# A change to a kernel

A Trainium2 kernel in Tile. Each change is traced through the code before it is run; then its result is given, and at the end why.

## The inputs

From the reference program:

~~~python
D_MODEL = 1024
BATCH = 1
SEQ = 1024
DEPTH = 1
CHUNK = 64
N_MIXERS = 2
HEAD_DIM = 64
N_HEADS = D_MODEL // HEAD_DIM
Q_BLOCK = 128
FOX_IN = 4 * D_MODEL + N_HEADS
D_FF = -(-8 * D_MODEL // (3 * 256)) * 256
DECAY_LORA = 64
AAA_LORA = 64
GATE_LORA = 128
N_FOX = (DEPTH + N_MIXERS - 1) // N_MIXERS
N_RWKV = DEPTH // N_MIXERS
DEEPNORM_ALPHA = (2 * DEPTH) ** 0.25
DEEPNORM_BETA = (8 * DEPTH) ** -0.25
LN_EPS = 1e-5
QK_EPS = 1e-6
GN_EPS = HEAD_DIM * 1e-5
FORGET_BIAS_INIT = 2.0
kernel_name = "fox_rwkv7_deepnorm_adaln_trunk"
_drawn_inputs = setup_inputs
def setup_inputs(seed: int = 0) -> dict:
    key = jax.random.key(seed)
    ks = iter(jax.random.split(key, 40))
    f32 = jnp.float32
    nrm = lambda shape, s: jax.random.normal(next(ks), shape, f32) * s
    D = D_MODEL
    fan = D ** -0.5
    fox_col_scale = jnp.ones((FOX_IN,), f32).at[2 * D:3 * D].set(DEEPNORM_BETA)
    rkv_scale = jnp.array([1.0, 1.0, DEEPNORM_BETA], f32).reshape(1, 3, 1, 1)
    return {
        "x": nrm((BATCH, SEQ, D), 1.0),
        "c": nrm((BATCH, D), 1.0),
        "ada_w": nrm((DEPTH, D, 6 * D), 0.5 * fan),
        "ada_b": nrm((DEPTH, 6 * D), 0.02),
        "ln_g": 1.0 + nrm((DEPTH, 2, D), 0.02),
        "ln_b": nrm((DEPTH, 2, D), 0.02),
        "ffn_w_in": nrm((DEPTH, D, 2 * D_FF), fan),
        "ffn_w_out": nrm((DEPTH, D_FF, D), D_FF ** -0.5 * DEEPNORM_BETA),
        "fox_w_in": nrm((N_FOX, D, FOX_IN), fan) * fox_col_scale,
        "fox_b_f": FORGET_BIAS_INIT + nrm((N_FOX, N_HEADS), 0.1),
        "fox_q_g": 1.0 + nrm((N_FOX, HEAD_DIM), 0.02),
        "fox_k_g": 1.0 + nrm((N_FOX, HEAD_DIM), 0.02),
        "fox_w_o": nrm((N_FOX, D, D), fan * DEEPNORM_BETA),
        "rwkv_mu": jax.random.uniform(next(ks), (N_RWKV, 6, D), f32, 0.0, 1.0),
        "rwkv_w_rkv": nrm((N_RWKV, 3, D, D), fan) * rkv_scale,
        "rwkv_w0": nrm((N_RWKV, D), 0.5),
        "rwkv_w1": nrm((N_RWKV, D, DECAY_LORA), fan),
        "rwkv_w2": nrm((N_RWKV, DECAY_LORA, D), 0.1 * DECAY_LORA ** -0.5),
        "rwkv_a0": nrm((N_RWKV, D), 0.1),
        "rwkv_a1": nrm((N_RWKV, D, AAA_LORA), fan),
        "rwkv_a2": nrm((N_RWKV, AAA_LORA, D), 0.1 * AAA_LORA ** -0.5),
        "rwkv_g1": nrm((N_RWKV, D, GATE_LORA), fan),
        "rwkv_g2": nrm((N_RWKV, GATE_LORA, D), GATE_LORA ** -0.5),
        "rwkv_k_k": 0.85 + nrm((N_RWKV, D), 0.05),
        "rwkv_k_a": 1.0 + nrm((N_RWKV, D), 0.05),
        "rwkv_r_k": nrm((N_RWKV, N_HEADS, HEAD_DIM), 0.1),
        "rwkv_lnx_g": 1.0 + nrm((N_RWKV, D), 0.02),
        "rwkv_lnx_b": nrm((N_RWKV, D), 0.02),
        "rwkv_w_o": nrm((N_RWKV, D, D), fan * DEEPNORM_BETA),
    }
def setup_inputs(seed=0):
    import zlib
    import numpy as np
    out = dict(_drawn_inputs(seed))
    spreads = {}
    factors = {'ada_b': 6.923, 'fox_b_f': 64.0, 'fox_q_g': 54.23, 'fox_k_g': 57.667}
    for name, (base, spread) in spreads.items():
        noise = np.random.default_rng([zlib.crc32(name.encode()), seed]).standard_normal(out[name].shape)
        drawn = base * np.exp(spread * noise) if base else spread * noise
        out[name] = __import__('jax').numpy.asarray(drawn.astype(out[name].dtype))
    for name, factor in factors.items():
        out[name] = (out[name] * factor).astype(out[name].dtype)
    return out
~~~

## The kernel

This version passes the check below.

~~~python
from contextlib import ExitStack
import concourse.bass as bass
import concourse.tile as tile
from concourse import mybir
from concourse.masks import make_identity
from concourse._compat import with_exitstack
F32 = mybir.dt.float32
F32R = mybir.dt.float32r
BF16 = mybir.dt.bfloat16
AF = mybir.ActivationFunctionType
ALU = mybir.AluOpType
AX = mybir.AxisListType
PSUM = bass.MemoryType.PSUM
P = 128
T = 1024
D = 1024
H = 16
HD = 64
DFF = 2816
KT = D // P
TT = T // P
NP = H // 2
ALPHA = 2.0 ** 0.25
LN_EPS = 1e-5
QK_EPS = 1e-6
NEG = -1.0e30
HALVES = (1, 0)
LAG = 2
GC = (1, 0, 3, 2, 1, 3, 2, 1, 2, 2, 5, 2)
def f32(ap):
    return ap.bitcast(F32)
def move(nc, dst, src):
    (nc.sync).dma_start(dst.bitcast(F32), src.bitcast(F32))
@with_exitstack
def fox_trunk_kernel(
    ctx: ExitStack,
    tc: tile.TileContext,
    x: bass.AP,
    c: bass.AP,
    ada_w: bass.AP,
    ada_b: bass.AP,
    ln_g: bass.AP,
    ln_b: bass.AP,
    ffn_w_in: bass.AP,
    ffn_w_out: bass.AP,
    fox_w_in: bass.AP,
    fox_b_f: bass.AP,
    fox_q_g: bass.AP,
    fox_k_g: bass.AP,
    fox_w_o: bass.AP,
    out: bass.AP,
):
    nc = tc.nc
    x2 = x[0]
    adaw = ada_w[0]
    win = fox_w_in[0]
    wo = fox_w_o[0]
    fwi = ffn_w_in[0]
    fwo = ffn_w_out[0]
    out2 = out[0]
    const = ctx.enter_context(tc.tile_pool(name="const", bufs=1))
    ident = const.tile([P, P], F32, name="ident")
    make_identity(nc, ident)
    identb = const.tile([P, P], BF16, name="identb")
    nc.vector.tensor_copy(identb, ident)
    maskb = const.tile([P, P], BF16, name="maskb")
    nc.gpsimd.memset(maskb, 0.0)
    nc.gpsimd.affine_select(
        out=maskb, in_=maskb, compare_op=ALU.is_ge, fill=NEG, base=0,
        pattern=[[-1, P]], channel_multiplier=1,
    )
    ones = const.tile([P, P], F32, name="ones")
    nc.vector.memset(ones, 1.0)
    nhalf = const.tile([P, 16], F32, name="nhalf")
    nc.vector.memset(nhalf, -0.5)
    psS = ctx.enter_context(tc.tile_pool(name="psS", bufs=1, space=PSUM, reuse_waits="tile"))
    ps_cm = tc.tile_pool(name="ps", bufs=1, space=PSUM, reuse_waits="tile")
    ps = ps_cm.__enter__()
    def bankS(name):
        return psS.tile([P, 2, 512], F32, name=name, tag="S", bufs=2)
    def bank(tag, name):
        return ps.tile([P, 512], F32, name=name, tag=tag, bufs=3 if tag == "T" else 1)
    dram = ctx.enter_context(tc.tile_pool(name="dram", bufs=1, space=bass.MemoryType.DRAM))
    nc.scalar.preload_act_table_set("natural_log_exp_and_others")
    pro_cm = tc.tile_pool(name="pro", bufs=1, side="right", reuse_waits="tile")
    pro = pro_cm.__enter__()
    rows_c = pro.tile([KT, P], F32, name="rows_c")
    nc.sync.dma_start(rows_c, c.rearrange("o (k p) -> (o k) p", p=P))
    rows_a = pro.tile([6 * KT, P], F32, name="rows_a")
    nc.sync.dma_start(rows_a, ada_b.rearrange("o (k p) -> (o k) p", p=P))
    tp = bank("T", "tp_c")
    nc.tensor.transpose(tp[:, 0:KT], rows_c, ident[:KT, :KT])
    craw = const.tile([P, KT], F32, name="craw")
    nc.vector.tensor_copy(craw, tp[:, 0:KT])
    cden = const.tile([P, KT], F32, name="cden")
    nc.scalar.activation(cden, craw, AF.Exp, scale=-1.0)
    nc.vector.tensor_scalar(cden, cden, 1.0, None, op0=ALU.add)
    nc.vector.reciprocal(cden, cden)
    ccol = const.tile([P, KT], F32, name="ccol")
    nc.vector.tensor_tensor(ccol, craw, cden, ALU.mult)
    tp = bank("T", "tp_ab")
    nc.tensor.transpose(tp[:, 0:48], rows_a, ident[:48, :48])
    bcol = const.tile([P, 48], F32, name="bcol")
    nc.vector.tensor_copy(bcol, tp[:, 0:48])
    sh1 = const.tile([P, KT], F32, name="sh1")
    sc1 = const.tile([P, KT], F32, name="sc1")
    gate1b = const.tile([P, D], F32, name="gate1b")
    gate2b = const.tile([P, D], F32, name="gate2b")
    colA = const.tile([P, KT], F32, name="colA")
    colB = const.tile([P, KT], F32, name="colB")
    hTp = ctx.enter_context(tc.tile_pool(name="hT", bufs=1, reuse_waits="tile"))
    hTh, hTl = [None, None], [None, None]
    for th in (1, 0):
        hTh[th] = hTp.tile([P, KT, 512], F32R, name=f"hTh{th}", tag=f"h{th}")
        hTl[th] = hTp.tile([P, KT, 512], F32R, name=f"hTl{th}", tag=f"l{th}")
    qs = [dram.tile([2, P, T], F32R, name=f"qs{p}") for p in range(NP)]
    ks = [dram.tile([2, P, T], F32R, name=f"ks{p}") for p in range(NP)]
    vs = [dram.tile([8, T, P], F32R, name=f"vs{i}") for i in range(2)]
    fq = dram.tile([H, 4, T], F32R, name="fq")
    fk = dram.tile([H, 4, T], F32R, name="fk")
    rs_d = [[dram.tile([8, P], F32, name=f"rsd{p}_{hf}") for hf in range(2)] for p in range(NP)]
    wt_cm = tc.tile_pool(name="wt", bufs=1, reuse_waits="tile")
    wt = wt_cm.__enter__()
    def split_w(src_ap, shape, raw_tag, tag, name, pool, raw_bufs, bufs, eng=None):
        raw = pool.tile(shape, F32, name=f"{name}r", tag=raw_tag, bufs=raw_bufs)
        nc.sync.dma_start(raw, src_ap)
        hi = pool.tile(shape, F32R, name=f"{name}h", tag=tag + "h", bufs=bufs)
        lo = pool.tile(shape, F32R, name=f"{name}l", tag=tag + "l", bufs=bufs)
        nc.scalar.copy(hi, raw)
        (eng or nc.vector).tensor_tensor(lo, raw, f32(hi), ALU.subtract)
        return hi, lo
    def load_chunk(col, name, pool_from=4):
        r = []
        for k2 in range(KT // 2):
            src = win[k2 * 256:(k2 + 1) * 256, col:col + 512].rearrange("(k p) e -> p k e", p=P)
            r.append(split_w(src, [P, 2, 512], "wr", "w", f"{name}_{k2}", wt, 3, 6,
                             nc.gpsimd if k2 >= pool_from else nc.vector))
        return r
    def mm3(acc, k, kn, lh, ll, rh, rl):
        nc.tensor.matmul(acc, lh, rh, start=(k == 0), stop=False)
        nc.tensor.matmul(acc, lh, rl, start=False, stop=False)
        nc.tensor.matmul(acc, ll, rh, start=False, stop=(k == kn - 1))
    def proj_mm(acc, tt, kt, w):
        th, o = divmod(tt, 4)
        wh, wl = w[kt // 2]
        mm3(acc, kt, KT, hTh[th][:, kt, o * P:(o + 1) * P], hTl[th][:, kt, o * P:(o + 1) * P],
            wh[:, kt % 2, :], wl[:, kt % 2, :])
    accS = [bankS("acc0_0"), bankS("acc0_1")]
    accs = [accS[0][:, 0, :], accS[0][:, 1, :], accS[1][:, 0, :], accS[1][:, 1, :]]
    accs += [bank("O", "acc0_4"), bank("T", "acc0_5")]
    w0, xks = [], {}
    def pro_ada(kt):
        aw = pro.tile([P, KT, 2, P], F32, name=f"aw{kt}", tag="aw", bufs=4)
        for n in range(2):
            nc.sync.dma_start(
                aw[:, :, n, :],
                adaw[:, n * D + kt * P:n * D + (kt + 1) * P].rearrange("(k p) m -> p k m", p=P),
            )
        xk = pro.tile([P, TT, P], F32, name=f"xk{kt}", tag="xk", bufs=4)
        nc.sync.dma_start(xk, x2[:, kt * P:(kt + 1) * P].rearrange("(t p) m -> p t m", p=P))
        xks[kt] = xk
        aa = pro.tile([P, 2, 2, P], F32, name=f"aa{kt}", tag="aa", bufs=2)
        for k in range(KT):
            a = aa[:, k % 2]
            if k < 2:
                nc.vector.tensor_scalar(a, aw[:, k], ccol[:, k:k + 1], None, op0=ALU.mult)
            else:
                nc.vector.scalar_tensor_tensor(a, aw[:, k], ccol[:, k:k + 1], a, op0=ALU.mult, op1=ALU.add)
        nc.vector.tensor_tensor(aa[:, 0], aa[:, 0], aa[:, 1], ALU.add)
        mp = bank("T", f"mp{kt}")
        for n in range(2):
            nc.tensor.matmul(mp[:, n:n + 1], aa[:, 0, n, :], ones[:, 0:1], start=True, stop=True)
        nc.vector.tensor_scalar(sh1[:, kt:kt + 1], mp[:, 0:1], bcol[:, kt:kt + 1], None, op0=ALU.add)
        nc.vector.tensor_scalar(sc1[:, kt:kt + 1], mp[:, 1:2], 1.0, bcol[:, 8 + kt:9 + kt],
                                op0=ALU.add, op1=ALU.add)
        if kt % 2 == 0:
            src = win[kt * P:(kt + 2) * P, 0:512].rearrange("(k p) e -> p k e", p=P)
            w0.append(split_w(src, [P, 2, 512], "wr", "w", f"q0_{kt // 2}", wt, 3, 6))
    pro_ada(0)
    pro_ada(1)
    for kt in range(KT):
        xk = xks[kt]
        if kt + 2 < KT:
            pro_ada(kt + 2)
        for th in range(2):
            xt = bank("T", f"xt{kt}_{th}")
            for i in range(4):
                nc.tensor.transpose(xt[:, i * P:(i + 1) * P], xk[:, th * 4 + i, :], ident)
            nc.scalar.activation(hTh[th][:, kt, :], xt, AF.Identity,
                                 scale=sc1[:, kt:kt + 1], bias=sh1[:, kt:kt + 1])
            h32 = pro.tile([P, 512], F32, name=f"h32_{kt}_{th}", tag="h32", bufs=3)
            nc.scalar.activation(h32, xt, AF.Identity,
                                 scale=sc1[:, kt:kt + 1], bias=sh1[:, kt:kt + 1])
            nc.gpsimd.tensor_tensor(hTl[th][:, kt, :], h32, f32(hTh[th][:, kt, :]), ALU.subtract)
        wh, wl = w0[kt // 2]
        for part in range(2):
            for tt, a in enumerate(accs):
                th, o = divmod(tt, 4)
                cs = slice(o * P, (o + 1) * P)
                if part == 0:
                    nc.tensor.matmul(a, hTh[th][:, kt, cs], wh[:, kt % 2, :], start=(kt == 0), stop=False)
                    nc.tensor.matmul(a, hTh[th][:, kt, cs], wl[:, kt % 2, :], start=False, stop=False)
                else:
                    nc.tensor.matmul(a, hTl[th][:, kt, cs], wh[:, kt % 2, :], start=False, stop=(kt == KT - 1))
    pro_cm.__exit__(None, None, None)
    ld0_cm = tc.tile_pool(name="ld0", bufs=1, side="right", reuse_waits="tile")
    ld = [ld0_cm.__enter__()]
    pv_cm = tc.tile_pool(name="pv", bufs=1, side="right", reuse_waits="tile")
    pv = pv_cm.__enter__()
    pw_cm = tc.tile_pool(name="pw", bufs=1, side="right", reuse_waits="tile")
    pw = pw_cm.__enter__()
    gcol = pw.tile([P, 2], F32, name="gcol")
    for i, g in enumerate((fox_q_g, fox_k_g)):
        for r in range(2):
            nc.sync.dma_start(gcol[r * HD:(r + 1) * HD, i:i + 1], g.rearrange("o d -> d o"))
    nc.vector.tensor_scalar(gcol[:, 0:1], gcol[:, 0:1], HD ** -0.5, None, op0=ALU.mult)
    bf = pw.tile([H, 1], F32, name="bf")
    nc.sync.dma_start(bf, fox_b_f.rearrange("o h -> h o"))
    xh = {}
    def qk_norm(acc, tt, nm):
        sq = pw.tile([P, 8, HD], F32, name=f"sq{nm}{tt}", tag="sq", bufs=2)
        a3 = acc.rearrange("p (h d) -> p h d", d=HD)
        nc.scalar.activation(sq, a3, AF.Square)
        ms = pw.tile([P, 8], F32, name=f"ms{nm}{tt}", tag="ms", bufs=2)
        nc.vector.tensor_reduce(ms, sq, axis=AX.X, op=ALU.add)
        nc.vector.tensor_scalar(ms, ms, 1.0 / HD, QK_EPS, op0=ALU.mult, op1=ALU.add)
        ri = pw.tile([P, 8], F32, name=f"ri{nm}{tt}", tag="ri", bufs=2)
        nc.gpsimd.tensor_tensor(ri, ms, nhalf[:, 0:8], ALU.pow)
        qn = pw.tile([P, 8, HD], F32, name=f"qn{nm}{tt}", tag="qn", bufs=7)
        nc.vector.tensor_tensor(qn, a3, ri.unsqueeze(2).to_broadcast([P, 8, HD]), ALU.mult)
        xh[nm, tt] = qn
    def qk_store(nm, ci, th):
        gi, dst = (0, qs) if nm[0] == "q" else (1, ks)
        g = gcol[:, gi:gi + 1]
        for p2 in range(2):
            st = bankS(f"st{nm}{th}{p2}")
            for i in range(4):
                qn = xh[nm, th * 4 + i].rearrange("p h d -> p (h d)")
                for k in range(2):
                    pr = p2 * 2 + k
                    nc.tensor.transpose(st[:, k, i * P:(i + 1) * P], qn[:, pr * P:(pr + 1) * P], ident)
            hi = pw.tile([P, 2, 512], F32R, name=f"qh{nm}{th}{p2}", tag="qth", bufs=1)
            lo = pw.tile([P, 2, 512], F32R, name=f"ql{nm}{th}{p2}", tag="qtl", bufs=1)
            nc.scalar.activation(hi, st, AF.Copy, scale=g)
            nc.vector.scalar_tensor_tensor(lo, st, g, f32(hi), op0=ALU.mult, op1=ALU.subtract)
            for k in range(2):
                d = dst[ci * 4 + p2 * 2 + k]
                for part, tl in ((0, hi), (1, lo)):
                    move(nc, d[part, :, th * 512:(th + 1) * 512], tl[:, k, :])
    def v_store(acc, tt, ci):
        vt = pv.tile([P, 4, 4, HD], F32R, name=f"vt{ci}{tt}", tag="vt", bufs=2)
        a4 = acc.rearrange("p (a b d) -> p a b d", b=2, d=HD)
        nc.scalar.copy(vt[:, :, 0::3, :], a4)
        nc.vector.tensor_tensor(vt[:, :, 1:3, :], a4, f32(vt[:, :, 0::3, :]), ALU.subtract)
        move(
            nc, vs[ci][:, tt * P:(tt + 1) * P, :].rearrange("h p e -> p h e"),
            vt.rearrange("p a b d -> p (a b d)").rearrange("p (h e) -> p h e", e=P),
        )
    def forget():
        wfr = pw.tile([P, KT, H], F32, name="wfr")
        nc.sync.dma_start(wfr, win[:, 3 * D:3 * D + H].rearrange("(k p) h -> p k h", p=P))
        wf = pw.tile([P, KT, 48], F32R, name="wf")
        nc.vector.memset(f32(wf), 0.0)
        nc.scalar.copy(wf[:, :, 0:H], wfr)
        nc.vector.tensor_tensor(wf[:, :, 32:48], wfr, f32(wf[:, :, 0:H]), ALU.subtract)
        onesr = pw.tile([H, 512], F32R, name="onesr")
        nc.vector.tensor_scalar(onesr, ones[:H, 0:1].to_broadcast([H, 512]), 1.0, None, op0=ALU.mult)
        prev = []
        def half(th):
            a = bank("T", f"fa{th}")
            for kt in range(KT):
                nc.tensor.matmul(a[:48, :], wf[:, kt, :], hTh[th][:, kt, :], start=(kt == 0), stop=False)
                nc.tensor.matmul(a[:48, :], wf[:, kt, :], hTl[th][:, kt, :], start=False, stop=(kt == KT - 1))
            def tl(nm, dt=F32):
                return pw.tile([H, 512], dt, name=f"{nm}{th}", tag=nm, bufs=1)
            t0 = tl("f0")
            nc.scalar.copy(t0, a[32:48, :])
            z = tl("f1")
            nc.vector.scalar_tensor_tensor(z, a[:H, :], bf[:, 0:1], t0, op0=ALU.add, op1=ALU.add)
            az = tl("f2")
            nc.vector.scalar_tensor_tensor(az, z, -1.0, z, op0=ALU.mult, op1=ALU.max)
            e = tl("f0")
            nc.scalar.activation(e, az, AF.Exp, scale=-1.0)
            w = tl("f2")
            nc.vector.tensor_scalar(w, e, 1.0, None, op0=ALU.add)
            lw = tl("f3")
            nc.scalar.activation(lw, w, AF.Ln)
            d = tl("f4")
            nc.vector.scalar_tensor_tensor(d, w, 1.0, e, op0=ALU.subtract, op1=ALU.subtract)
            nc.vector.reciprocal(w, w)
            nc.vector.tensor_tensor(d, d, w, ALU.mult)
            nc.vector.tensor_tensor(d, d, lw, ALU.subtract)
            lf = tl("f3")
            nc.vector.scalar_tensor_tensor(lf, z, 0.0, d, op0=ALU.min, op1=ALU.add)
            F = pw.tile([H, 512], F32, name=f"F{th}", tag=f"F{th}")
            nc.vector.tensor_tensor_scan(F, ones[:H, 0:1].to_broadcast([H, 512]), lf,
                                         prev[0][:, 511:512] if prev else 0.0, op0=ALU.mult, op1=ALU.add)
            prev.append(F)
            if th:
                warm = pw.tile([H, 1], F32, name="warm")
                nc.scalar.activation(warm, F[:, 511:512], AF.Tanh)
            Fh, Fl = tl("f0", F32R), tl("f2", F32R)
            nc.scalar.copy(Fh, F)
            nc.vector.tensor_tensor(Fl, F, f32(Fh), ALU.subtract)
            nh, nl = tl("f4", F32R), tl("f1", F32R)
            nc.vector.tensor_scalar(nh, f32(Fh), -1.0, None, op0=ALU.mult)
            nc.vector.tensor_scalar(nl, f32(Fl), -1.0, None, op0=ALU.mult)
            cs = slice(th * 512, (th + 1) * 512)
            for r in range(2):
                move(nc, fq[:, r, cs], onesr)
                move(nc, fk[:, 2 + r, cs], onesr)
            move(nc, fq[:, 2, cs], Fh)
            move(nc, fq[:, 3, cs], Fl)
            move(nc, fk[:, 0, cs], nh)
            move(nc, fk[:, 1, cs], nl)
        return half
    def out_bank(tt, name):
        return bank("O" if tt % 4 == 3 else "T", name)
    def chunk(kind, nm, ci, w, pre=(), side=None):
        for tt in range(TT):
            if tt < len(pre):
                acc = pre[tt]
            else:
                acc = out_bank(tt, f"{nm}acc{tt}")
                for kt in range(KT):
                    proj_mm(acc, tt, kt, w)
            if kind == "v":
                v_store(acc, tt, ci)
            else:
                qk_norm(acc, tt, nm)
            for f in later.pop(0, []):
                f()
            if side and tt in side:
                side[tt]()
            if kind == "qk" and tt % 4 == 3:
                later.setdefault(3 if tt < len(pre) else 2, []).append(lambda th=tt // 4: qk_store(nm, ci, th))
            for k in sorted(later):
                later.setdefault(k - 1, []).extend(later.pop(k))
    later = {}
    cols = {n: pw.tile([P, KT], F32, name=f"c{n}") for n in (3, 4)}
    def ada_piece(n, half):
        col = n * D + half * 512
        acc = pw.tile([P, 512], F32, name=f"ar{n}{half}", tag="ar", bufs=2)
        for k2 in range(KT // 2):
            raw = pw.tile([P, 2, 512], F32, name=f"aw2_{n}{half}{k2}", tag="aw2", bufs=2)
            nc.sync.dma_start(raw, adaw[k2 * 256:(k2 + 1) * 256, col:col + 512]
                              .rearrange("(k p) e -> p k e", p=P))
            for k in range(2):
                kk = k2 * 2 + k
                if kk == 0:
                    nc.vector.tensor_scalar(acc, raw[:, k], ccol[:, 0:1], None, op0=ALU.mult)
                else:
                    nc.vector.scalar_tensor_tensor(acc, raw[:, k], ccol[:, kk:kk + 1], acc,
                                                   op0=ALU.mult, op1=ALU.add)
        def finish():
            b = bank("T", f"arp{n}{half}")
            if n in (2, 5):
                dst = gate1b if n == 2 else gate2b
                abr = pw.tile([P, 512], F32, name=f"abr{n}{half}", tag="F1")
                nc.sync.dma_start(abr, ada_b[:, col:col + 512].to_broadcast([P, 512]))
                nc.tensor.matmul(b, ones, acc, start=True, stop=True)
                nc.vector.tensor_tensor(dst[:, half * 512:(half + 1) * 512], b, abr, ALU.add)
            else:
                for i in range(4):
                    nc.tensor.matmul(b[:, i:i + 1], acc[:, i * P:(i + 1) * P], ones[:, 0:1],
                                     start=True, stop=True)
                nc.vector.tensor_tensor(cols[n][:, half * 4:half * 4 + 4], b[:, 0:4],
                                        bcol[:, n * 8 + half * 4:n * 8 + half * 4 + 4], ALU.add)
        later.setdefault(3, []).append(finish)
    def ln1_cols():
        rows_l = pw.tile([2 * KT, P], F32, name="rows_l")
        nc.sync.dma_start(rows_l[0:8, :], ln_g[0, 0:1].rearrange("o (k p) -> (o k) p", p=P))
        nc.sync.dma_start(rows_l[8:16, :], ln_b[0, 0:1].rearrange("o (k p) -> (o k) p", p=P))
        b = bank("T", "lnp")
        nc.tensor.transpose(b[:, 0:16], rows_l, ident[:16, :16])
        nc.vector.tensor_scalar(cols[4], cols[4], 1.0, None, op0=ALU.add)
        nc.vector.tensor_tensor(colA, b[:, 0:8], cols[4], ALU.mult)
        nc.vector.tensor_tensor(colB, b[:, 8:16], cols[4], ALU.mult)
        nc.vector.tensor_tensor(colB, colB, cols[3], ALU.add)
    def piece(n, half):
        return lambda: ada_piece(n, half)
    def load(h):
        pr, s = divmod(h, 2)
        pool = ld[s]
        qa = pool.tile([P, T], F32R, name=f"qa{h}", tag="qa")
        ka = pool.tile([P, T], F32R, name=f"ka{h}", tag="ka")
        qb = pool.tile([68, T], F32R, name=f"qb{h}", tag="qb")
        kb = pool.tile([68, T], F32R, name=f"kb{h}", tag="kb")
        va = pool.tile([P, TT, P], F32R, name=f"va{h}", tag="va")
        rows = slice(s * HD, (s + 1) * HD)
        for r in range(2):
            move(nc, qa[r * HD:(r + 1) * HD, :], qs[pr][r, rows, :])
            move(nc, ka[r * HD:(r + 1) * HD, :], ks[pr][0, rows, :])
        move(nc, qb[0:HD, :], qs[pr][0, rows, :])
        move(nc, qb[HD:68, :], fq[h])
        move(nc, kb[0:HD, :], ks[pr][1, rows, :])
        move(nc, kb[HD:68, :], fk[h])
        move(nc, va, vs[h // 8][h % 8].rearrange("(k p) e -> p k e", p=P))
        return qa, qb, ka, kb, va
    gws = {}
    def gate_raw(pr):
        raw = ld[0].tile([P, KT, P], F32, name=f"wor{pr}", tag="owr", bufs=1)
        nc.sync.dma_start(raw, win[:, 3 * D + H + pr * P:3 * D + H + (pr + 1) * P]
                          .rearrange("(k p) e -> p k e", p=P))
        gws[pr] = [raw]
    wk0 = load_chunk(D, "k0", 1)
    chunk("qk", "q0", 0, w0, accs)
    wv0 = load_chunk(2 * D, "v0")
    chunk("qk", "k0", 0, wk0)
    wq1 = load_chunk(512, "q1")
    fh = forget()
    chunk("v", "v0", 0, wv0, side={1: piece(2, 0), 3: lambda: fh(0), 4: piece(2, 1), 6: lambda: fh(1)})
    wk1 = load_chunk(D + 512, "k1")
    chunk("qk", "q1", 1, wq1, side={1: piece(3, 0), 5: piece(3, 1)})
    wv1 = load_chunk(2 * D + 512, "v1")
    chunk("qk", "k1", 1, wk1, side={1: piece(4, 0), 5: piece(4, 1)})
    first = load(0)
    gate_raw(0)
    chunk("v", "v1", 1, wv1, side={0: piece(5, 0), 2: piece(5, 1), 5: ln1_cols})
    for k in sorted(later):
        for f in later.pop(k):
            f()
    pw_cm.__exit__(None, None, None)
    pv_cm.__exit__(None, None, None)
    wt_cm.__exit__(None, None, None)
    y_cm = tc.tile_pool(name="yp", bufs=1, side="right", reuse_waits="tile")
    yp = y_cm.__enter__()
    y32 = yp.tile([P, NP, T], F32, name="y32")
    at_cms = []
    def right(name):
        cm = tc.tile_pool(name=name, bufs=1, side="right", reuse_waits="tile")
        at_cms.append(cm)
        return cm.__enter__()
    a_o, ld1, a_p, a_t, at = [right(f"at_{n}") for n in "olptx"]
    ld.append(ld1)
    def scores(h, tl, lcs, probs):
        qa, qb, ka, kb, _ = tl
        s = h % 2
        def product(j, o, c0, w):
            q = slice(j * P, (j + 1) * P)
            nc.tensor.matmul(o, qa[:, q], ka[:, c0:c0 + w], start=True, stop=False)
            nc.tensor.matmul(o, qb[:, q], kb[:, c0:c0 + w], start=False, stop=True)
        def softmax(j, view, diag, pv, axis):
            hf, jj = divmod(j, 4)
            nc.vector.tensor_tensor(diag, diag, maskb, ALU.add)
            nm = at.tile([P, 1], F32, name=f"nm{h}_{j}", tag="nm", bufs=8)
            nc.vector.tensor_reduce(nm, view, axis=axis, op=ALU.max, negate=True)
            nc.scalar.activation(pv, view, AF.Exp, bias=nm, accum_out=lcs[hf][:, s * 4 + jj:s * 4 + jj + 1])
        for j in (4, 5, 6, 7):
            w = (j + 1) * P // 2
            st = bankS(f"s{h}_{j}")
            pt = a_p.tile([P, 2 * w], F32, name=f"p{h}_{j}", tag=f"p{j}", bufs=2)
            probs[j] = pt
            product(j, st[:, 0, 0:w], 0, w)
            yield
            product(j, st[:, 1, 0:w], w, w)
            softmax(j, st[:, :, 0:w], st[:, 1, w - P:w], pt.rearrange("p (a b) -> p a b", a=2), AX.XY)
            yield
        for j in (0, 2):
            st = bankS(f"s{h}_{j}")
            pt = a_p.tile([P, (2 * j + 3) * P], F32, name=f"p{h}_{j}", tag=f"p{j}", bufs=2)
            for i in range(2):
                probs[j + i] = pt[:, i * (j + 1) * P:]
                product(j + i, st[:, i, 0:(j + i + 1) * P], 0, (j + i + 1) * P)
                if i == 0:
                    yield
            for i in range(2):
                L = (j + i + 1) * P
                softmax(j + i, st[:, i, 0:L], st[:, i, L - P:L], probs[j + i][:, 0:L], AX.X)
            yield
    def values(h, tl, probs):
        va = tl[4]
        s = h % 2
        os_ = {}
        def product(hf, kbk, c0, ph, pl):
            nkb = 4 * (hf + 1)
            if kbk == 0:
                os_[hf] = bank("O", f"o{h}_{hf}")
            o = os_[hf]
            nc.tensor.matmul(o[:, c0:], va[:, kbk, :], ph[:, c0:], start=(kbk == 0), stop=False)
            nc.tensor.matmul(o[:, c0:], va[:, kbk, :], pl[:, c0:], start=False, stop=(kbk == nkb - 1))
            if kbk == nkb - 1:
                mine = slice(s * HD, (s + 1) * HD)
                other = slice((1 - s) * HD, (2 - s) * HD)
                tmp = at.tile([P, 512], F32, name=f"yt{h}_{hf}", tag="yt", bufs=1)
                nc.scalar.copy(tmp[mine, :], o[other, :])
                nc.vector.tensor_tensor(y32[mine, h // 2, hf * 512:(hf + 1) * 512], o[mine, :], tmp[mine, :],
                                        ALU.add)
                if s:
                    gate(h // 2, hf)
        for hf in HALVES:
            for kbk in range(4 * (hf + 1)):
                j0 = max(kbk - 4 * hf, 0)
                tb = bank("T", f"t{h}_{hf}_{kbk}")
                for jj in range(j0, 4):
                    nc.tensor.transpose(tb[:, jj * P:(jj + 1) * P],
                                        probs[hf * 4 + jj][:, kbk * P:(kbk + 1) * P], ident)
                c0 = j0 * P
                ph = a_t.tile([P, 512], F32R, name=f"ph{h}_{hf}_{kbk}", tag="ph", bufs=4)
                pl = a_t.tile([P, 512], F32R, name=f"pl{h}_{hf}_{kbk}", tag="pl", bufs=4)
                nc.scalar.copy(ph[:, c0:], tb[:, c0:])
                nc.vector.tensor_tensor(pl[:, c0:], tb[:, c0:], f32(ph[:, c0:]), ALU.subtract)
                while wait and len(wait) >= LAG + (wait[0][1][1] == 0):
                    f, a = wait.pop(0)
                    f(*a)
                wait.append((product, (hf, kbk, c0, ph, pl)))
                yield
    def gate_weights(pr, part):
        raw = gws[pr][0][:, part * 4:part * 4 + 4, :]
        wh = a_o.tile([P, 4, P], F32R, name=f"woh{pr}{part}", tag=f"owh{part}", bufs=1)
        wl = a_o.tile([P, 4, P], F32R, name=f"wol{pr}{part}", tag=f"owl{part}", bufs=1)
        nc.scalar.copy(wh, raw)
        nc.vector.tensor_tensor(wl, raw, f32(wh), ALU.subtract)
        gws[pr].append((wh, wl))
    def gates():
        gate_weights(0, 0)
        for pr in range(NP):
            gate_weights(pr, 1)
            for hf in HALVES:
                a = bank("T", f"og{pr}_{hf}")
                for kt in range(KT):
                    if hf == HB and kt == 5 and pr + 1 < NP:
                        gate_raw(pr + 1)
                        gate_weights(pr + 1, 0)
                    wh, wl = gws[pr][1 + kt // 4]
                    for n, (l, r) in enumerate(((wh, hTh), (wl, hTh), (wh, hTl))):
                        nc.tensor.matmul(a, l[:, kt % 4, :], r[hf][:, kt, :], start=(kt == 0 and n == 0),
                                         stop=(kt == KT - 1 and n == 2))
                        if kt == KT - 1 and n == 2:
                            sg = at.tile([P, 512], F32, name=f"sg{pr}_{hf}", tag="sg", bufs=2)
                            nc.scalar.activation(sg, a, AF.Tanh, scale=0.5)
                            nc.gpsimd.tensor_scalar(sg, sg, 0.5, 0.5, op0=ALU.mult, op1=ALU.add)
                            sgs[pr, hf] = sg
                        yield
    def inverse_sums(pr, hf, lc):
        rc = at.tile([P, 8], F32, name=f"rc{pr}_{hf}", tag="rc", bufs=2)
        nc.vector.reciprocal(rc, lc)
        tb = bank("T", f"rt{pr}_{hf}")
        nc.tensor.transpose(tb[:8, 0:P], rc, ident)
        rr = at.tile([8, P], F32, name=f"rr{pr}_{hf}", tag="rr", bufs=2)
        nc.vector.tensor_copy(rr, tb[:8, 0:P])
        nc.sync.dma_start(rs_d[pr][hf], rr)
        lb = at.tile([P, 512], F32, name=f"lb{pr}_{hf}", tag="lb", bufs=2)
        rsrc = rs_d[pr][hf].rearrange("(s j) p -> s (j p)", s=2)
        for s in range(2):
            nc.sync.dma_start(lb[s * HD:(s + 1) * HD, :], rsrc[s:s + 1, :].to_broadcast([HD, 512]))
        return lb
    def gate(pr, hf):
        lbs = state[pr][1]
        nc.gpsimd.tensor_tensor(lbs[hf], lbs[hf], sgs[pr, hf], ALU.mult)
        y = y32[:, pr, hf * 512:(hf + 1) * 512]
        nc.gpsimd.tensor_tensor(y, y, lbs[hf], ALU.mult)
    h2h, h2l = [None, None], [None, None]
    HA, HB = HALVES
    def open_h2(hf, pool, tags):
        h2h[hf] = pool.tile([P, KT, 512], F32R, name=f"h2h{hf}", tag=tags[0])
        h2l[hf] = pool.tile([P, KT, 512], F32R, name=f"h2l{hf}", tag=tags[1])
    def wo_weights(hf, cc, raws):
        cs = slice(cc * 256, (cc + 1) * 256)
        w = []
        for k4 in range(2):
            nm = f"wo{hf}{cc}{k4}"
            pool, tag, n = raws[k4]
            raw = pool.tile([P, 4, 256], F32, name=f"{nm}r", tag=tag, bufs=n)
            nc.sync.dma_start(raw, wo[k4 * 512:(k4 + 1) * 512, cs].rearrange("(k p) e -> p k e", p=P))
            if cc % 2 == 0:
                wh, wl = [ld[0].tile([P, 4, 256], F32R, name=nm + n, tag=("qa", "ka", "qb", "kb")[k4 * 2 + i])
                          for i, n in enumerate("hl")]
            else:
                wh, wl = [wow.tile([P, 4, 256], F32R, name=nm + n, tag="w" + n, bufs=2) for n in "hl"]
            nc.scalar.copy(wh, raw)
            nc.vector.tensor_tensor(wl, raw, f32(wh), ALU.subtract)
            w.append((wh, wl))
        return w
    def split_y(hf, pr, yh, yl, eng):
        y = y32[:, pr, hf * 512:(hf + 1) * 512]
        nc.scalar.copy(yh[:, pr, :], y)
        eng.tensor_tensor(yl[:, pr, :], y, f32(yh[:, pr, :]), ALU.subtract)
    def run(g, n=1):
        for _ in range(n):
            next(g, None)
    state = {}
    def start(h):
        pr = h // 2
        if h % 2 == 0:
            state[pr] = {hf: at.tile([P, 8], F32, name=f"lc{pr}_{hf}", tag="lc", bufs=4) for hf in HALVES}, {}
        tl, probs = (load(h) if h else first), {}
        return tl, probs, scores(h, tl, state[pr][0], probs)
    sgs, gg = {}, gates()
    cur, wait = start(0), []
    run(cur[2], 12)
    for h in range(H):
        pr = h // 2
        nxt = start(h + 1) if h + 1 < H else None
        v = values(h, cur[0], cur[1])
        for step in range(12):
            if h % 2 and step in (2, 4):
                hf = HALVES[step // 2 - 1]
                state[pr][1][hf] = inverse_sums(pr, hf, state[pr][0][hf])
            if h == H - 1:
                if step == 1:
                    open_h2(HB, hTp, (f"h{HA}", f"l{HA}"))
                    yh, yl = h2h[HB], h2l[HB]
                if 2 <= step < 2 + NP - 1:
                    split_y(HA, step - 2, yh, yl, nc.gpsimd)
                if step == 6:
                    wo_first = wo_weights(HA, 0, ((ld[0], "owr", 1), (ld[0], "va", 1)))
            run(gg, GC[step])
            run(v)
            if nxt:
                run(nxt[2])
        cur = nxt
    for f, a in wait:
        f(*a)
    for cm in reversed(at_cms):
        cm.__exit__(None, None, None)
    accs2 = {}
    for hf, tag in ((HA, "h"), (HB, "l")):
        accs2[hf] = hTp.tile([P, 4, D], F32, name=f"acc{hf}", tag=f"{tag}{HB}")
    open_h2(HA, ctx.enter_context(tc.tile_pool(name="h2p", bufs=1, reuse_waits="tile")), ("h", "l"))
    def row(tt):
        return accs2[tt // 4][:, tt % 4, :]
    def ln_stats(pool, st, name):
        mv = pool.tile([P, 2], F32, name=f"mv{name}", tag="mv", bufs=2)
        nc.vector.bn_aggr(mv, st)
        ve = pool.tile([P, 1], F32, name=f"ve{name}", tag="ve", bufs=2)
        nc.vector.tensor_scalar(ve, mv[:, 1:2], LN_EPS, None, op0=ALU.add)
        rstd = pool.tile([P, 1], F32, name=f"rstd{name}", tag="rstd", bufs=2)
        nc.gpsimd.tensor_tensor(rstd, ve, nhalf[:, 0:1], ALU.pow)
        return mv, rstd
    def norm1(sts, hf, pool):
        for i in range(4):
            tt = hf * 4 + i
            mv, rstd = ln_stats(pool, sts[i], f"a{tt}")
            nc.vector.tensor_scalar(row(tt), row(tt), mv[:, 0:1], rstd[:, 0:1],
                                    op0=ALU.subtract, op1=ALU.mult)
    def ffn_in(hf, pool, tag, n, k2s):
        for k2 in k2s:
            sp = bankS(f"h2t{hf}{k2}")
            for k in range(2):
                for i in range(4):
                    kt = k2 * 2 + k
                    nc.tensor.transpose(sp[:, k, i * P:(i + 1) * P],
                                        row(hf * 4 + i)[:, kt * P:(kt + 1) * P], ident)
            for k in range(2):
                kt = k2 * 2 + k
                b = sp[:, k, :]
                nc.scalar.activation(h2h[hf][:, kt, :], b, AF.Identity,
                                     scale=colA[:, kt:kt + 1], bias=colB[:, kt:kt + 1])
                h32 = pool.tile([P, 512], F32, name=f"h32b{hf}{kt}", tag=tag, bufs=n)
                nc.scalar.activation(h32, b, AF.Identity,
                                     scale=colA[:, kt:kt + 1], bias=colB[:, kt:kt + 1])
                nc.vector.tensor_tensor(h2l[hf][:, kt, :], h32, f32(h2h[hf][:, kt, :]), ALU.subtract)
    wor_cm, wow_cm, wop_cm = [tc.tile_pool(name=n, bufs=1, side="right", reuse_waits="tile")
                              for n in ("wor", "wow", "wop")]
    wor, wow, wop = wor_cm.__enter__(), wow_cm.__enter__(), wop_cm.__enter__()
    yh0 = wop.tile([P, KT, 512], F32R, name="yh")
    yl0 = wop.tile([P, KT, 512], F32R, name="yl")
    stats = {}
    for hf in HALVES:
        sts = stats[hf] = [None] * 4
        for i in range(4):
            tt = hf * 4 + i
            nc.sync.dma_start(row(tt), x2[tt * P:(tt + 1) * P, :])
        if hf == HA:
            split_y(HA, NP - 1, yh, yl, nc.vector)
        else:
            yh, yl = yh0, yl0
        for cc in range(4):
            cs = slice(cc * 256, (cc + 1) * 256)
            w = wo_first if hf == HA and cc == 0 else wo_weights(hf, cc, ((wor, "wr", 2),) * 2)
            if hf == HA and cc:
                for pr in range((cc - 1) * 3, min(cc * 3, NP)):
                    split_y(HB, pr, yh0, yl0, nc.vector)
            for i in range(4):
                tt = hf * 4 + i
                a = out_bank(i, f"wa{tt}_{cc}")[:, 0:256]
                for kt in range(KT):
                    wh, wl = w[kt // 4]
                    mm3(a, kt, KT, yh[:, kt, i * P:(i + 1) * P], yl[:, kt, i * P:(i + 1) * P],
                        wh[:, kt % 4, :], wl[:, kt % 4, :])
                tmp = wop.tile([P, 256], F32, name=f"zt{tt}_{cc}", tag="zt", bufs=2)
                nc.vector.tensor_tensor(tmp, a, gate1b[:, cs], ALU.mult)
                nc.vector.scalar_tensor_tensor(row(tt)[:, cs], row(tt)[:, cs], ALPHA, tmp,
                                               op0=ALU.mult, op1=ALU.add)
                if cc == 0:
                    sts[i] = wop.tile([P, 4, 6], F32, name=f"st{tt}", tag="st", bufs=5)
                nc.vector.bn_stats(sts[i][:, cc, :], row(tt)[:, cs])
            if hf == HB and cc == 0:
                ffn_in(HA, wop, "h32", 1, range(4))
        norm1(sts, hf, wop)
    for cm in (wop_cm, wow_cm, wor_cm, y_cm, ld0_cm, ps_cm):
        cm.__exit__(None, None, None)
    ps2 = ctx.enter_context(tc.tile_pool(name="ps2", bufs=1, space=PSUM, reuse_waits="tile"))
    fpa = ctx.enter_context(tc.tile_pool(name="fpa", bufs=1, side="right", reuse_waits="tile"))
    fpb = ctx.enter_context(tc.tile_pool(name="fpb", bufs=1, side="right", reuse_waits="tile"))
    fp = ctx.enter_context(tc.tile_pool(name="fp", bufs=1, side="right", reuse_waits="tile"))
    NF = DFF // P
    def load_win(ff):
        w = []
        for n in range(2):
            col = n * DFF + ff * P
            raw = fpa.tile([P, KT, P], F32, name=f"wi{ff}{n}r", tag="wir", bufs=2)
            nc.sync.dma_start(raw, fwi[:, col:col + P].rearrange("(k p) e -> p k e", p=P))
            hi = (fpb if ff % 2 else fpa).tile([P, KT, P], F32R, name=f"wi{ff}{n}h", tag="wih", bufs=2)
            lo = (fpb if ff % 2 else fpa).tile([P, KT, P], F32R, name=f"wi{ff}{n}l", tag="wil", bufs=2)
            nc.scalar.copy(hi, raw)
            nc.vector.tensor_tensor(lo, raw, f32(hi), ALU.subtract)
            w.append((hi, lo))
        return w
    def hidden(ff, hf, w, uh, ul, mid=None):
        g = ps2.tile([P, 512], F32, name=f"g{ff}{hf}", tag="g", bufs=2)
        u = ps2.tile([P, 512], F32, name=f"u{ff}{hf}", tag="u", bufs=2)
        for a, (wh, wl) in ((g, w[0]), (u, w[1])):
            if mid and a is u:
                mid()
            for kt in range(KT):
                mm3(a, kt, KT, wh[:, kt, :], wl[:, kt, :], h2h[hf][:, kt, :], h2l[hf][:, kt, :])
        sl = fpa.tile([P, 512], F32, name=f"sl{ff}{hf}", tag="sl", bufs=2)
        nc.scalar.activation(sl, g, AF.Silu)
        u32 = fpa.tile([P, 512], F32, name=f"u32{ff}{hf}", tag="u32", bufs=2)
        nc.vector.tensor_tensor(u32, sl, u, ALU.mult)
        nc.scalar.copy(uh, u32)
        nc.vector.tensor_tensor(ul, u32, f32(uh), ALU.subtract)
    def load_wout(ff):
        raw = fp.tile([P, D], F32, name=f"wq{ff}r", tag="wqr", bufs=1)
        nc.sync.dma_start(raw, fwo[ff * P:(ff + 1) * P, :])
        nc.vector.tensor_tensor(raw, raw, gate2b, ALU.mult)
        hi, lo = [fp.tile([P, D], F32R, name=f"wq{ff}{n}", tag="wq" + n, bufs=4)
                  for n in "hl"]
        nc.scalar.copy(hi, raw)
        nc.vector.tensor_tensor(lo, raw, f32(hi), ALU.subtract)
        return hi, lo
    groups = [2] * 9 + [4]
    g0 = 0
    for G in groups:
        last = g0 + G == NF
        us = [[None, None] for _ in range(G)]
        for i0 in range(0, G, 2):
            ws = [load_win(g0 + i0 + i) for i in range(2)]
            for hf in HALVES:
                for i in range(2):
                    ff = g0 + i0 + i
                    uh, ul = [fp.tile([P, 512], F32R, name=f"u{n}{ff}{hf}", tag="u" + n, bufs=8) for n in "hl"]
                    hidden(ff, hf, ws[i], uh, ul, None if ff != 1 or hf == HB else
                           lambda: ffn_in(HB, fpa, "u32", 2, range(2, 4)))
                    if ff == 0 and hf == HA:
                        ffn_in(HB, fpa, "u32", 2, range(2))
                    us[i0 + i][hf] = (uh, ul)
        if g0 == 0:
            for n, src in enumerate((ln_g, ln_b)):
                gb = fp.tile([P, D], F32, name=f"gb{n}", tag="wq" + "hl"[n], bufs=4)
                nc.sync.dma_start(gb, src[0, 0:1].to_broadcast([P, D]))
                nc.scalar.mul(gb, gb, ALPHA)
                for tt in range(TT):
                    eng = nc.vector
                    eng.tensor_tensor(row(tt), row(tt), gb, ALU.mult if n == 0 else ALU.add)
        wq = [load_wout(g0 + i) for i in range(G)]
        if last:
            lnr = []
            for n, src in enumerate((ln_g, ln_b)):
                t = fpa.tile([P, D], F32, name=f"ln2_{n}", tag="wir", bufs=2)
                nc.sync.dma_start(t, src[0, 1:2].to_broadcast([P, D]))
                lnr.append(t)
        tiles = [hf * 4 + o for hf in HALVES for o in range(4)]
        for tt in tiles:
            hf, o = divmod(tt, 4)
            end = last and tt == tiles[-1]
            cuts = [(0, 512), (512, 768), (768, 896), (896, 1024)] if end else [(0, 512), (512, 1024)]
            st = fp.tile([P, 4, 6], F32, name=f"st2_{tt}", tag="st2", bufs=2) if last else None
            a = row(tt)
            if last and o % 2:
                ys = [ps2.tile([P, 512], F32, name=f"y{g0}_{tt}{cc}", tag="gu"[cc % 2], bufs=2)[:, 0:c1 - c0]
                      for cc, (c0, c1) in enumerate(cuts)]
            else:
                y = bankS(f"y{g0}_{tt}").rearrange("p a b -> p (a b)")
                ys = [y[:, c0:c1] for c0, c1 in cuts]
            for cc, (c0, c1) in enumerate(cuts):
                cs = slice(c0, c1)
                for i in range(G):
                    uh, ul = us[i][hf]
                    wh, wl = wq[i]
                    mm3(ys[cc], i, G, uh[:, o * P:(o + 1) * P], ul[:, o * P:(o + 1) * P], wh[:, cs], wl[:, cs])
                todo = range(len(cuts)) if cc else ()
                for k in () if not last else (cc,) if o % 2 else todo:
                    ks = slice(*cuts[k])
                    nc.vector.tensor_tensor(a[:, ks], ys[k], a[:, ks], ALU.add)
                    nc.vector.bn_stats(st[:, k, :], a[:, ks])
            if not last:
                nc.vector.tensor_tensor(a, y, a, ALU.add)
                continue
            mv, rstd = ln_stats(fp, st[:, 0:len(cuts), :], f"b{tt}")
            rows = slice(tt * P, (tt + 1) * P)
            parts = ((0, 640), (640, D)) if end else ((0, D),)
            for n in range(2):
                for c0, c1 in parts:
                    b = a[:, c0:c1]
                    nc.vector.scalar_tensor_tensor(b, b, (mv, rstd)[n][:, 0:1], lnr[n][:, c0:c1],
                                                   op0=(ALU.subtract, ALU.mult)[n], op1=(ALU.mult, ALU.add)[n])
                    if n:
                        nc.sync.dma_start(out2[rows, c0:c1], b)
        g0 += G
_INS = ["x", "c", "ada_w", "ada_b", "ln_g", "ln_b", "ffn_w_in", "ffn_w_out", "fox_w_in", "fox_b_f",
        "fox_q_g", "fox_k_g", "fox_w_o"]
_OUTS = [((1, 1024, 1024), "float32")]
_BACC = {"dynamic_dma_scratch_size": 1024}
def kernel(**inputs):
    import numpy as _np
    import concourse.bacc as _bacc
    import concourse.tile as _tile
    from concourse import mybir as _mybir
    from concourse.bass_utils import run_bass_kernel_spmd as _run
    nc = _bacc.Bacc("TRN2", target_bir_lowering=False, num_devices=1, **_BACC)
    arrays, args = {}, []
    for name in _INS:
        a = _np.ascontiguousarray(inputs[name])
        arrays[f"in_{name}_dram"] = a
        args.append(nc.dram_tensor(f"in_{name}_dram", a.shape, _mybir.dt.from_np(a.dtype), kind="ExternalInput").ap())
    for i, (shape, dtype) in enumerate(_OUTS):
        dt = _mybir.dt.from_np(_np.dtype(dtype))
        args.append(nc.dram_tensor(f"out_{i}_dram", shape, dt, kind="ExternalOutput").ap())
    with _tile.TileContext(nc) as tc:
        fox_trunk_kernel(tc, *args)
    r = _run(nc, [arrays], core_ids=[0])
    got = tuple(r.results[0][f"out_{i}_dram"] for i in range(len(_OUTS)))
    return got[0]
~~~

## The check

Each version is built for the chip and then run in the instruction-level simulator with its race detector on. The run must end, and the outputs must be finite and agree with the reference within bounds. A version can fail by a data race, a semaphore race, a deadlock, NaN or inf, wrong values, a read of memory that it has not written, or a refusal by the build. The simulator fills memory that was never written with NaN and refuses most reads of bytes that still belong to an earlier tile. Tile gives a tile its slot at its first write; tiles of one tag take their slots in the order in which the code first writes them, while other ready work may be reordered; a deadlock over slots is found when the kernel is built.

## Change 1, to the kernel above

~~~diff
--- before.py
+++ after.py
@@ -148,50 +148,71 @@
     accS = [bankS("acc0_0"), bankS("acc0_1")]
     accs = [accS[0][:, 0, :], accS[0][:, 1, :], accS[1][:, 0, :], accS[1][:, 1, :]]
     accs += [bank("O", "acc0_4"), bank("T", "acc0_5")]
-    w0, xks = [], {}
-    def pro_ada(kt):
-        aw = pro.tile([P, KT, 2, P], F32, name=f"aw{kt}", tag="aw", bufs=4)
+    w0, aws, xks, aas, xts = [], {}, {}, {}, {}
+    def pro_load(kt):
+        aws[kt] = pro.tile([P, KT, 2, P], F32, name=f"aw{kt}", tag="aw", bufs=4)
         for n in range(2):
             nc.sync.dma_start(
-                aw[:, :, n, :],
+                aws[kt][:, :, n, :],
                 adaw[:, n * D + kt * P:n * D + (kt + 1) * P].rearrange("(k p) m -> p k m", p=P),
             )
-        xk = pro.tile([P, TT, P], F32, name=f"xk{kt}", tag="xk", bufs=4)
-        nc.sync.dma_start(xk, x2[:, kt * P:(kt + 1) * P].rearrange("(t p) m -> p t m", p=P))
-        xks[kt] = xk
-        aa = pro.tile([P, 2, 2, P], F32, name=f"aa{kt}", tag="aa", bufs=2)
+        xks[kt] = pro.tile([P, TT, P], F32, name=f"xk{kt}", tag="xk", bufs=4)
+        nc.sync.dma_start(xks[kt], x2[:, kt * P:(kt + 1) * P].rearrange("(t p) m -> p t m", p=P))
+    def pro_w(k2):
+        src = win[k2 * 256:(k2 + 1) * 256, 0:512].rearrange("(k p) e -> p k e", p=P)
+        w0.append(split_w(src, [P, 2, 512], "wr", "w", f"q0_{k2}", wt, 3, 6))
+    def pro_sum(kt):
+        aa = aas[kt] = pro.tile([P, 2, 2, P], F32, name=f"aa{kt}", tag="aa", bufs=4)
         for k in range(KT):
             a = aa[:, k % 2]
             if k < 2:
-                nc.vector.tensor_scalar(a, aw[:, k], ccol[:, k:k + 1], None, op0=ALU.mult)
+                nc.vector.tensor_scalar(a, aws[kt][:, k], ccol[:, k:k + 1], None, op0=ALU.mult)
             else:
-                nc.vector.scalar_tensor_tensor(a, aw[:, k], ccol[:, k:k + 1], a, op0=ALU.mult, op1=ALU.add)
-        nc.vector.tensor_tensor(aa[:, 0], aa[:, 0], aa[:, 1], ALU.add)
+                nc.vector.scalar_tensor_tensor(a, aws[kt][:, k], ccol[:, k:k + 1], a, op0=ALU.mult, op1=ALU.add)
+        if kt:
+            nc.vector.tensor_tensor(aa[:, 0], aa[:, 0], aa[:, 1], ALU.add)
+    def pro_cols(kt):
         mp = bank("T", f"mp{kt}")
         for n in range(2):
-            nc.tensor.matmul(mp[:, n:n + 1], aa[:, 0, n, :], ones[:, 0:1], start=True, stop=True)
+            m = 1 if kt else 2
+            for i in range(m):
+                nc.tensor.matmul(mp[:, n:n + 1], aas[kt][:, i, n, :], ones[:, 0:1],
+                                 start=(i == 0), stop=(i == m - 1))
         nc.vector.tensor_scalar(sh1[:, kt:kt + 1], mp[:, 0:1], bcol[:, kt:kt + 1], None, op0=ALU.add)
         nc.vector.tensor_scalar(sc1[:, kt:kt + 1], mp[:, 1:2], 1.0, bcol[:, 8 + kt:9 + kt],
                                 op0=ALU.add, op1=ALU.add)
-        if kt % 2 == 0:
-            src = win[kt * P:(kt + 2) * P, 0:512].rearrange("(k p) e -> p k e", p=P)
-            w0.append(split_w(src, [P, 2, 512], "wr", "w", f"q0_{kt // 2}", wt, 3, 6))
-    pro_ada(0)
-    pro_ada(1)
-    for kt in range(KT):
-        xk = xks[kt]
-        if kt + 2 < KT:
-            pro_ada(kt + 2)
+    def pro_xt(kt):
         for th in range(2):
-            xt = bank("T", f"xt{kt}_{th}")
+            xt = xts[kt, th] = bank("T", f"xt{kt}_{th}")
             for i in range(4):
-                nc.tensor.transpose(xt[:, i * P:(i + 1) * P], xk[:, th * 4 + i, :], ident)
+                nc.tensor.transpose(xt[:, i * P:(i + 1) * P], xks[kt][:, th * 4 + i, :], ident)
+    def pro_h(kt):
+        for th in range(2):
+            xt = xts[kt, th]
             nc.scalar.activation(hTh[th][:, kt, :], xt, AF.Identity,
                                  scale=sc1[:, kt:kt + 1], bias=sh1[:, kt:kt + 1])
             h32 = pro.tile([P, 512], F32, name=f"h32_{kt}_{th}", tag="h32", bufs=3)
             nc.scalar.activation(h32, xt, AF.Identity,
                                  scale=sc1[:, kt:kt + 1], bias=sh1[:, kt:kt + 1])
-            nc.gpsimd.tensor_tensor(hTl[th][:, kt, :], h32, f32(hTh[th][:, kt, :]), ALU.subtract)
+            eng = nc.gpsimd if kt or th else nc.vector
+            eng.tensor_tensor(hTl[th][:, kt, :], h32, f32(hTh[th][:, kt, :]), ALU.subtract)
+    pro_load(0)
+    pro_sum(0)
+    pro_xt(0)
+    pro_cols(0)
+    pro_h(0)
+    pro_w(0)
+    pro_load(1)
+    for kt in range(KT):
+        if kt + 2 < KT:
+            pro_load(kt + 2)
+            if kt % 2 == 0:
+                pro_w(kt // 2 + 1)
+        if kt + 1 < KT:
+            pro_sum(kt + 1)
+            pro_xt(kt + 1)
+            pro_cols(kt + 1)
+            pro_h(kt + 1)
         wh, wl = w0[kt // 2]
         for part in range(2):
             for tt, a in enumerate(accs):
~~~

### Trace

1. Hunk by hunk.
 - `pro_ada` is split into `pro_load` (`aw`, `xk`), `pro_w` (tags `wr`, `wh`, `wl`), `pro_sum` (`aa`, now 4 buffers) and `pro_cols` (PSUM `mp`, then `sh1`/`sc1`).
 - For kt = 0 the add of the two `aa` halves is dropped, and two accumulating matmuls per column take its place.
 - The loop body is split into `pro_xt` (transposes into `xt`, tag T) and `pro_h` (activations and the `hTl` subtract, on VectorE for kt = 0, th = 0).
 - The driver now runs `pro_xt`, then `pro_cols`, then `pro_h`, one kt ahead of the matmuls into `accs`.

2. Data for `pro_load` and `pro_w`. `pro_load(0)` and `pro_load(1)` come before the loop, and trip kt calls `pro_load(kt + 2)` up to 7. Every `aws[k]` and `xks[k]` is therefore filled before `pro_sum(k)` and `pro_xt(k)`. `pro_w(0)` comes before the loop; `pro_w(1)`, `pro_w(2)` and `pro_w(3)` come at kt = 0, 2 and 4. `w0[kt // 2]` at kt = 2, 4 and 6 needs entries 1, 2 and 3, all appended by then. The `wh` and `wl` tags have 6 buffers and four tiles use them. No name is read before it is written.

3. Is the kt = 0 column sum still right? `aa[:, 0]` holds the even terms and `aa[:, 1]` the odd ones. For n = 0 the matmul with i = 0 starts and the one with i = 1 accumulates into `mp[:, 0:1]`; then n = 1 does the same in column 1. The Trainium skill's PSUM page says that a starting matmul clears the written bits of the whole bank and not its data. The n = 0 group is complete when n = 1 starts, so column 0 keeps its sum, and column 1's second matmul finds its bit set and adds. The result matches the old add-then-multiply.

4. Is the VectorE subtract legal? `h32` and `hTh` are both in SBUF and both start at partition 0, so their quadrants are equal. The output is an F32R tile in SBUF, as in `split_w`. Legal.

5. Space. `aa` is 2*2*128*4 = 2048 bytes, and two more buffers add 4096 bytes per partition. Approximate live sum:
 - `const`: about 10 KiB.
 - `hT`: four tiles of 16 KiB, 64 KiB.
 - `wt`: 12 + 24 + 24 = 60 KiB.
 - `pro`: 1 + 32 + 16 + 8 + 6 = 63 KiB.
 
 That is about 197 KiB, against 224 KiB active less the small scratch that `_BACC` asks for. The margin is well over 5 KiB.

6. PSUM slots of tag T. `bank` gives `bufs=3 if tag == "T" else 1`. With S at two double banks and O at one, 4 + 1 + 3 = 8 banks, so nothing is spare. One of the T tiles is long-lived: `accs += [bank("O", "acc0_4"), bank("T", "acc0_5")]`. Its first write is in the kt = 0 trip, and its last reader is `qk_norm` for tt = 5 in `chunk("qk", "q0", 0, w0, accs)`, after all eight kt trips.

7. Order of T first writes in the new code:
 - `tp_c`, `tp_ab`: each freed after a copy.
 - Prologue: `xt0_0`, `xt0_1`, `mp0`.
 - Trip kt = 0: `xt1_0`, `xt1_1`, `mp1`, then `acc0_5`.
 - Trip kt = 1: `xt2_0`, `xt2_1`, `mp2`.
 - Trip kt = 2: `xt3_0`, `xt3_1`, `mp3`, and so on.

8. Prologue by hand. `tp_c` and `tp_ab` are freed by their copies. `xt0_0`, `xt0_1` and `mp0` take all three slots. `mp0` is read by the two `tensor_scalar` instructions that write `sh1[:, 0:1]` and `sc1[:, 0:1]`, and is then free. `pro_h(0)` reads the two `xt0` tiles with those columns and frees them. Three slots are enough.

9. Trip kt = 0. `xt1_0`, `xt1_1` and `mp1` take the three slots as the `xt0` and `mp0` tiles go. `mp1` gives `sc1[:, 1:2]`, and `pro_h(1)` frees `xt1_0` and `xt1_1`. `acc0_5` then takes one slot, and keeps it.

10. Trip kt = 1: two slots remain for `xt2_0`, `xt2_1` and `mp2`. Can `xt2_0` leave before `mp2` needs its place? Its only readers are in `pro_h(2)`: `nc.scalar.activation(hTh[th][:, kt, :], xt, AF.Identity, scale=sc1[:, kt:kt + 1], bias=sh1[:, kt:kt + 1])` and the same into `h32`. They need `sc1[:, 2:3]` and `sh1[:, 2:3]`, which are written only from `mp2` in `pro_cols(2)`. So `mp2` waits for a slot of `xt2_0` or `xt2_1`, and those wait for the activations, which wait for `mp2`.

11. Could `acc0_5` release its slot instead? It takes a write at every kt up to 7 and reads `hTh[1][:, 2, ...]`, which `pro_h(2)` produces. Its release depends on the same stalled activations.

12. Could `mp2` be placed ahead of `xt2_0` by reordering, or `xt2` ahead of `acc0_5`? Tiles of one tag are first written in code order, and the code writes `acc0_5`, `xt2_0`, `xt2_1`, `mp2`. The reordering of other ready work does not alter that sequence. In the old code `mp2` to `mp7` were written before the `xt` tiles that need them: at kt = 1, `mp3` came before `xt1_0`, and was freed by VectorE alone. Two free slots were enough there; the new order needs three at once.

13. Remaining places. The `aa` tiles with 4 buffers and `h32` with 3 release normally. `accs` matmuls in trip kt read `hTh`/`hTl` column kt from an earlier `pro_h`, so they have no missing producer. No semaphore is written by hand.

14. Forecast. Steps 10 to 12 give a closed cycle over the three T slots at kt = 2, which does not depend on the schedule. The arithmetic, space and operands close. The kernel should be stopped as a slot deadlock when it is built, before any value is computed.

Verdict before the run: it deadlocks (chance of passing: 3 in 100).

### Result

The version deadlocked.

~~~text
DeadlockException: Deadlock detected!
Tile mp2_297 (needed by I-298, InstMatmult from kernel.py::179) is waiting for a slot of tag 'T' of pool 'ps' (bufs=3); all of that tag's slots are held by acc0_5_159, xt2_0_287, xt2_1_292.
Tile q0acc7_799 (needed by I-800, InstMatmult from kernel.py::140) is waiting for a slot of tag 'O' of pool 'ps' (bufs=1); all of that tag's slots are held by acc0_4_158.
Tile aa6_513 (needed by I-514, InstTensorScalarPtr from kernel.py::169) is waiting for a slot of tag 'aa' of pool 'pro' (bufs=4); all of that tag's slots are held by aa2_277, aa3_339, aa4_395, aa5_457.
Tile xk7_511 (needed by I-512, InstDMACopy from kernel.py::160) is waiting for a slot of tag 'xk' of pool 'pro' (bufs=4); all of that tag's slots are held by xk3_275, xk4_331, xk5_393, xk6_449.
Tile acc1_6905 (needed by I-6923, InstDMACopy from kernel.py::685) is waiting for a slot of tag 'h0' of pool 'hT' (bufs=1); all of that tag's slots are held by hTh0_115.
Tile acc0_6906 (needed by I-7477, InstDMACopy from kernel.py::685) is waiting for a slot of tag 'l0' of pool 'hT' (bufs=1); all of that tag's slots are held by hTl0_116.
Tile k0_2h_667 (needed by I-669, InstTensorCopy from kernel.py::129) is waiting for a slot of tag 'wh' of pool 'wt' (bufs=6); all of that tag's slots are held by k0_0h_655, k0_1h_661, q0_0h_201, q0_1h_217, q0_2h_335, q0_3h_453.
Tile v0_1r_839 (needed by I-840, InstDMACopy from kernel.py::126) is waiting for a slot of tag 'wr' of pool 'wt' (bufs=3); all of that tag's slots are held by k0_2r_665, k0_3r_671, v0_0r_833.
If the tiles on a line above must be live at the same time, raise bufs= for their tag or give some of them another tag.
  line 843, in kernel: with _tile.TileContext(nc) as tc:
~~~

## Trying a fix

Step 10 found it: `mp2_297` waits on tag `T`, `bufs=3`, held by `acc0_5_159`, `xt2_0_287` and `xt2_1_292`. A repair must write and free `mp2` before both `xt2` tiles; swapping the two calls inside the loop does so without an extra PSUM bank.

~~~diff
--- before.py
+++ after.py
@@ -211,6 +211,6 @@
         if kt + 1 < KT:
             pro_sum(kt + 1)
+            pro_cols(kt + 1)
             pro_xt(kt + 1)
-            pro_cols(kt + 1)
             pro_h(kt + 1)
         wh, wl = w0[kt // 2]
~~~

Beside `acc0_5`, two slots remain. `mp2` needs only `aa2`, is freed by the two `tensor_scalar` reads, and leaves room for `xt2_0` and `xt2_1`, which `pro_h(2)` frees; later trips repeat this. The prologue keeps its order, with three free slots. The other waiting lines should clear as a consequence, since their tiles release as before. The remaining risk is a second fault in the paired matmuls of `mp0`, whose values had not been computed. Chance of passing: 91 in 100.

The patched version passed the check.

The run confirms that the slot cycle is gone, though nothing ran on a chip. The swap cures the fault and gives up the `pro_xt` before `pro_cols` order inside the loop; the prologue keeps it. "must write and free `mp2` before both `xt2` tiles" is too strong: placing it between `xt2_0` and `xt2_1` also breaks the cycle. "needs only `aa2`" omits `ones[:, 0:1]`.

## Why change 1 failed

The deciding rule, that tiles of one tag take slots in the order of their first writes and free them after their last access, comes from Tile; the message shows who holds the slots and who waits. Why the holders stay is not in the message; it is read off the code, in steps 10 and 11.

On a chip. The build stops while the instructions are being ordered, so no program exists and nothing reaches a chip.

The trace in hindsight. The forecast was right, and by the right cause: steps 10 to 12 name the holders and the waiter, as the message does.
Step 14's "at kt = 2" fits only the argument of `pro_xt` and `pro_cols`: the loop is in trip kt = 1 there, as step 10 has it.
Step 2's "four tiles use them" is true only of the tiles that `pro_w` makes: `load_chunk` uses the same tags, and the message shows `k0_0h` and `k0_1h` in slots of `wh`.
The result settles that Tile does not place `mp2` ahead of `xt2_0`; the patched version passed with that order written in the code.

To carry over. When a change reorders first writes within a tag, count the slots that long-lived tiles leave, and check that whenever a tile waits, at least one holder can be released without that tile or any tile of the tag written after it.
